# A change to a kernel

A Trainium2 kernel in raw Bass. Each change is traced through the code before it is run; then its result is given, and at the end why.

## The inputs

From the reference program:

~~~python
D_MODEL = 1024
BATCH = 1
SEQ = 512
DEPTH = 1
HG_HEADS = 8
HG_DK = 128
HG_DV = D_MODEL // HG_HEADS
HG_CHUNK = 64
RET_HEADS = 8
RET_DV = D_MODEL // RET_HEADS
RET_DK = RET_DV // 2
RET_CHUNK = 128
ROPE_BASE = 10000.0
EPS = 1e-6
HG_Q = HG_HEADS * HG_DK
HG_V = HG_HEADS * HG_DV
RET_Q = RET_HEADS * RET_DK
RET_V = RET_HEADS * RET_DV
SPLITS = [HG_Q, HG_Q, HG_V, HG_V, RET_Q, RET_Q, RET_V, RET_V, D_MODEL, D_MODEL]
D_IN = sum(SPLITS)
DEPTH_2 = 2
N_A_LAYERS = DEPTH_2 // 2
N_B_LAYERS = DEPTH_2 - N_A_LAYERS
CONV_WIDTH = 31
HEAD_DIM = 64
N_HEADS = D_MODEL // HEAD_DIM
N_KV_HEADS = N_HEADS // 4
GROUP = N_HEADS // N_KV_HEADS
WINDOW = 128
BLOCK = 128
N_BUCKETS = 32
MAX_DISTANCE = 128
D_FF = -(-8 * D_MODEL // (3 * 256)) * 256
NEG_INF = -1e30
_drawn_inputs = setup_inputs
def setup_inputs(seed=0):
    out = dict(first_inputs(seed))
    for name, value in second_inputs(seed + 1).items():
        if name != "x":
            out[name + "_2"] = value
    return out
def setup_inputs(seed=0):
    import zlib
    import numpy as np
    out = dict(_drawn_inputs(seed))
    spreads = {}
    factors = {'norm_g': 3.268,
     'b_ada': 3.12,
     'hg_lb_logits': 7.003,
     'hg_norm_g': 8.0,
     'ret_norm_g': 8.0,
     'conv_b_pw1_2': 3.627,
     'conv_ln_b_2': 3.868,
     'norm_kv_2': 4.274,
     'sinks_2': 8.0}
    for name, (base, spread) in spreads.items():
        noise = np.random.default_rng([zlib.crc32(name.encode()), seed]).standard_normal(out[name].shape)
        drawn = base * np.exp(spread * noise) if base else spread * noise
        out[name] = __import__('jax').numpy.asarray(drawn.astype(out[name].dtype))
    for name, factor in factors.items():
        out[name] = (out[name] * factor).astype(out[name].dtype)
    return out
~~~

## The kernel

This version passes the check below. Parts that the changes do not touch are left out, as marked.

~~~python
from contextlib import ExitStack
import numpy as np
import concourse.bass as bass
from concourse import mybir
F32 = mybir.dt.float32
F32R = mybir.dt.float32r
I32 = mybir.dt.int32
ACT = mybir.ActivationFunctionType
ALU = mybir.AluOpType
AX_X = mybir.AxisListType.X
P = 128
T = 512
# ... lines 13 to 26 left out
FF_PARTS = (8, 8, 6)
MIXED_PARTS = 2
def ff_order():
    order, starts = [], [sum(FF_PARTS[:part]) for part in range(len(FF_PARTS))]
    for part, n in enumerate(FF_PARTS):
# ... lines 32 to 35 left out
FF_ORDER, FF_STARTS = ff_order()
FF_PAIRS = len(FF_ORDER)
FF_MIXES = sum(FF_PARTS[:MIXED_PARTS]) // 2
HALF = KC // 2
TH = T // 2
PAIRED = tuple(c + h * HALF for c in range(HALF) for h in range(2))
# ... lines 42 to 62 left out
    done, bank, last, order, runs, n = {c: 0 for c in DVE_CHUNKS}, {}, {}, [], [], 0
# ... lines 64 to 85 left out
GROUP = P // FOLD
# ... lines 87 to 96 left out
    for layer in range(2):
# ... lines 98 to 121 left out
class Steps:
    def __init__(self, eng, sem):
        self.eng, self.sem = eng, sem
# ... lines 125 to 130 left out
    def mark(self, ins):
        ins.then_inc(self.sem, 1)
        self.local += 1
        return self.local
    def wait(self, local=None):
        v = self.base + (self.local if local is None else local)
        self.eng.wait_ge(self.sem, v if self.i is None else self.i * self.per + v)
    def done(self, ins):
        self.mark(ins)
        self.wait()
def program(nc, weights, ada_in, xT, x_turned, vec_in, sinks_in, rel_in, ret_tab, lvl_in, eye_in, tri_in, hot_in, ident_in, taps_in,
            rel_scratch, glu_scratch, outT):
    ctx = ExitStack()
    with ctx:
        def sb(name, shape, dt=F32, where=ctx):
            return where.enter_context(nc.sbuf_tensor(name, shape, dt))
        def sem(name):
            return ctx.enter_context(nc.semaphore(name))
# ... lines 149 to 154 left out
        xa_mix = sb("xa_mix", [P, 4, HALF, 2, TH], F32R, where=xa_mem)
# ... lines 156 to 172 left out
        sq = sb("sq", [P, 2, T])
        lnv = sb("lnv", [P, T])
        rstd = sb("rstd", [P, T])
        hbuf = sb("hbuf", [P, 4, T])
        sink = sb("sink", [P, AH])
        sink_neg = sb("sink_neg", [P, AH])
        first = ExitStack()
# ... lines 180 to 219 left out
        second = ExitStack()
# ... lines 221 to 226 left out
        res = sb("res", [P, KC, T], where=second)
# ... lines 228 to 268 left out
        gps = ctx.enter_context(nc.psum_tensor("gps", [P, SLOTS, T], F32))
        aps = ctx.enter_context(nc.psum_tensor("aps", [P, 4, T], F32))
# ... lines 271 to 276 left out
        evicted = [sem(f"evicted{j}") for j in range(SLOTS)]
# ... lines 278 to 292 left out
        made = sem("made")
# ... lines 294 to 371 left out
        block_high = sem("block_high")
        block_ready = sem("block_ready")
        mix_made = sem("mix_made")
        mix_high = sem("mix_high")
        mix_ready = sem("mix_ready")
        silu_ready = sem("silu_ready")
# ... lines 378 to 384 stand in the diff
        half_added = sem("half_added")
        y_ready = sem("y_ready")
        out_done = sem("out_done")
        def vcol(name, c=0):
            return vec[:, VEC[name] + c:VEC[name] + c + 1]
        def vdyn(name, c):
# ... lines 391 to 409 left out
        products = [hbuf[:, 0, :], hbuf[:, 1, :], hbuf[:, 2, :], sq[:, 0, :], sq[:, 1, :]]
# ... lines 411 to 420 left out
        FIRST_SQUARES = [sq[:, 0, :], sq[:, 1, :]] + [hbuf[:, n, :] for n in range(4)]
        HALVES = (slice(0, TH), slice(TH, T))
        LAST_ROWS = [(c, HALVES[0]) for c in range(KC - 2)] + [(c, slice(0, T)) for c in range(KC - 2, KC)] + [(c, HALVES[1]) for c in range(KC - 2)]
        LAST_BANKS = (gps[:, 3, 0:TH], gps[:, 0, TH:])
        X_MIX, X_CONV_IN, X_PW2, X_KV, X_Q = range(5)
        UP_SUM, UP_ROW, GATE_ROW = ((aps[:, 2, 0:TH], gps[:, 2, 0:TH]), (aps[:, 3, 0:TH], gps[:, 3, 0:TH]), (gps[:, 0, :], gps[:, 1, :]))
        UP_ROWS = (aps[:, 2:4, 0:TH], gps[:, 2:4, 0:TH])
        NORM_BANK = gps[:, 1, :]
        MIX_BANKS, BLOCK_BANKS = aps[:, 0:2, :], aps[:, 2:4, :]
        MIX_T2, MIX_T3, MIX_T1, MIX_T4 = (MIX_BANKS[:, n // 2, n % 2 * TH:(n % 2 + 1) * TH] for n in range(4))
        SQUARES = [sq[:, 0, :], sq[:, 1, :]] + [squares[:, n, :] for n in range(5)] + [hbuf[:, 0, :]]
        def staged(f):
            return gps[:, 0:2, :] if f % FF_PAIRS == 0 else aps[:, 0:2, :]
        def block_bank(c):
            return hbuf[:, 2, :] if c == KC - 2 else BLOCK_BANKS[:, c % 2, :]
        def halves(ap):
            return ap.rearrange("p (a t) -> p a t", a=2)
        def blocks_of(w, s, sums=None):
            a, b = w[:, 2 * s, :], w[:, 2 * s + 1, :]
            made = {} if sums is None else {f"sum{n}": sums[:, s, at, :] for at, n in enumerate((1, 2, 4))}
            return {"w11": a[:, 0:T], "w12": a[:, T:], "diff": b[:, 0:T], "w22": b[:, T:], **made}
        hidden_mix = (xa_mix, xb_mix)
        def hid_single(m):
            at = 3 * 4 * TH if m == 0 else 4 * TH + (m - 1) * 2 * TH
            return (hid_bottom if m == 0 else hid_top)[:, at:at + 2 * TH].rearrange("p (h t) -> p h t", h=2)
        def hid_double(m):
            at = m * 4 * TH if m < 3 else 0
            return (hid_bottom if m < 3 else hid_top)[:, at:at + 4 * TH].rearrange("p (b h t) -> p b h t", b=2, h=2)
        def hid_mix(layer, m, h):
            return hidden_mix[layer][:, :, m, h, :].rearrange("p (a b) t -> p a b t", a=2)
# ... lines 451 to 456 stand in the diff
        U_KEYS = 7
        U_SC = (8, 9)
        U_STATE = 10
        U_AV = ((11, 12), (22, 23))
        U_NORM = ((13, 14), (24, 25))
# ... lines 462 to 464 left out
        def _(sp):
# ... lines 466 to 512 left out
            def ffn(layer):
                f0, up, down = layer * FF_PAIRS, START[f"up{layer}"], START[f"down{layer}"]
                loads(up, up + 1)
                for m in range(FF_PAIRS // 2):
                    loads_behind_sums(up + 1 + m, f0 + 2 * m)
# ... lines 518 to 527 left out
        def _(pool):
            TT = nc.gpsimd.tensor_tensor
            for j in range(SLOTS):
                pool.sem_inc(lo_ready[j], 1)
            def w_low(I, j):
                pool.wait_ge(hi_ready[j], I + 1)
                TT(w_lo[:, j, :], w_raw[:, j, :], w_hi[:, j, :].bitcast(F32), ALU.subtract).then_inc(lo_ready[j], 1)
            for j in range(3):
                w_low(0, j)
            with pool.Fori(0, PAIRS) as p:
                def head_low(e, r):
                    pool.wait_ge(osq_high, p * 4 + (2 * e + r + 1))
                    TT(osq_lo[:, r, :], hbuf[:, 2 + r, :], osq_hi[:, r, :].bitcast(F32), ALU.subtract).then_inc(osq_low, 1)
# ... lines 541 to 548 left out
            TT(lead_lo, mixed[:, 0, :], lead_hi.bitcast(F32), ALU.subtract).then_inc(lead_ready, 1)
# ... lines 550 to 555 left out
            def tap(i):
# ... lines 557 to 560 left out
                if c == SHARED_CHUNK and k == SHARED_AT:
                    pool.wait_ge(conv_done, TAPS_END.index(c) + 1)
# ... lines 563 to 579 left out
            pool.wait_ge(conv_done, TAPS_END.index(DVE_CHUNKS[0]) + 1)
# ... lines 581 to 584 left out
            pool.sem_inc(diff_low, 1)
# ... lines 586 to 589 left out
            def pair_low(I, f, s):
                raw, hi, lo = blocks_of(w_raw, s), blocks_of(w_hi, s, sum_hi), blocks_of(w_lo, s, sum_lo)
                pool.wait_ge(hi_ready[2 * s], I + 1)
                TT(lo["w11"], raw["w11"], hi["w11"].bitcast(F32), ALU.subtract).then_inc(first_low, 1)
                pool.wait_ge(raw_in[2 * s + 1], I * 16 + 16)
                pool.wait_ge(diff_low, f + 1)
                TT(diff[:], raw["w11"], raw["diff"], ALU.subtract).then_inc(diff_made, 1)
                TT(lo["w12"], raw["w12"], hi["w12"].bitcast(F32), ALU.subtract).then_inc(lo_ready[2 * s], 1)
                pool.wait_ge(diff_high, f + 1)
                TT(lo["diff"], diff[:], hi["diff"].bitcast(F32), ALU.subtract).then_inc(diff_low, 1)
                pool.wait_ge(hi_ready[2 * s + 1], I + 1)
                TT(lo["w22"], raw["w22"], hi["w22"].bitcast(F32), ALU.subtract).then_inc(lo_ready[2 * s + 1], 1)
# ... lines 602 to 607 left out
            def ffn(layer):
                f0, up, down = layer * FF_PAIRS, START[f"up{layer}"], START[f"down{layer}"]
# ... lines 610 to 623 left out
        def _(act):
            own = Steps(act, act_own)
            def w_high(I, j):
                act.wait_ge(raw_in[j], I * 16 + 16)
                act.wait_ge(tile_done[j], I + 1)
                nc.scalar.copy(w_hi[:, j, :], w_raw[:, j, :]).then_inc(hi_ready[j], 1)
# ... lines 630 to 786 left out
            for c in range(KC):
                if c in (0, KC - 1):
                    act.wait_ge(mixed_ready, 2 * PAIRS + (0 if c == 0 else 1))
                nc.scalar.copy(xa_hi[:, c, :], mixed[:, c, :]).then_inc(m_hi, 1)
# ... lines 791 to 812 left out
            nc.scalar.activation(sq[:, 0, :], lnv[:], ACT.Exp, scale=-1.0).then_inc(rstd_ready, 1)
# ... lines 814 to 816 left out
            nc.scalar.activation(sq[:, 0, :], lnv[:], ACT.Exp, scale=-0.5).then_inc(second_ready, 1)
# ... lines 818 to 861 left out
            for c in range(KC):
                act.wait_ge(h_ready, KC + c + 1)
                nc.scalar.activation(xa_hi[:, c, :], hbuf[:, c % 4, :], ACT.Silu, bias=vcol("ln_b", c)).then_inc(xh_ready, 1)
                nc.scalar.activation(conv[:, c, :], hbuf[:, c % 4, :], ACT.Silu, bias=vcol("ln_b", c)).then_inc(silu_done, 1)
            raw, high = [blocks_of(w_raw, s) for s in range(2)], [blocks_of(w_hi, s, sum_hi) for s in range(2)]
            def first_row_high(I, s):
                act.wait_ge(raw_in[2 * s], I * 16 + 16)
                act.wait_ge(tile_done[2 * s], I + 1)
                nc.scalar.copy(w_hi[:, 2 * s, :], w_raw[:, 2 * s, :]).then_inc(hi_ready[2 * s], 1)
            def last_block_high(I, s):
                act.wait_ge(raw_in[2 * s + 1], I * 16 + 16)
                act.wait_ge(tile_done[2 * s + 1], I + 1)
                nc.scalar.copy(high[s]["w22"], raw[s]["w22"]).then_inc(hi_ready[2 * s + 1], 1)
            def sums_high(I, f, s):
                act.wait_ge(tile_done[2 * s + 1], I + 1)
                act.wait_ge(sum_made, 3 * f + 2)
                nc.scalar.copy(sum_hi[:, s, 0:2, :], staged(f)).then_inc(sum_high, 1)
            def last_sum_high(f, s):
                act.wait_ge(sum_made, 3 * f + 3)
                nc.scalar.copy(high[s]["sum4"], staged(f)[:, 0, :]).then_inc(sum_high, 1)
            def diff_to_high(I, f, s):
                act.wait_ge(diff_made, f + 1)
                act.wait_ge(tile_done[2 * s + 1], I + 1)
                nc.scalar.copy(high[s]["diff"], diff[:]).then_inc(diff_high, 1)
            def copied(f, step, dst, src):
                act.wait_ge(product_done, 4 * f + step)
                nc.scalar.copy(dst, src).then_inc(partial_copied, 1)
            def residual_mix(layer, phase, n, x_mix, first_ahead=0):
                gain = lambda c: vcol("norm_ffn", layer * KC + PAIRED[c])
                up, f0 = START[f"up{layer}"], layer * FF_PAIRS
                def scale(c):
# ... lines 893 to 898 left out
                    nc.scalar.mul(block_bank(c), res[:, PAIRED[c], :], gain(c)).then_inc(scaled, 1)
                def top_high(m):
                    nc.scalar.mul(x_blocks[:, 0, m, 0, :], res[:, PAIRED[2 * m], 0:TH], gain(2 * m)).then_inc(block_high, 1)
                def bottom_high(m):
                    nc.scalar.mul(x_blocks[:, 1:3, m, 0, :], halves(res[:, PAIRED[2 * m + 1], :]), gain(2 * m + 1)).then_inc(block_high, 1)
# ... lines 904 to 908 left out
                def mixes_high(m):
                    act.wait_ge(mix_made, HALF * layer + m + 1)
                    nc.scalar.copy(x_mix[:, :, m, 0, :], MIX_BANKS.rearrange("p a (b t) -> p (a b) t", t=TH)).then_inc(mix_high, 1)
                def square(c):
                    nc.scalar.activation(SQUARES[c], res[:, PAIRED[c], :], ACT.Square).then_inc(sq_ready, 1)
# ... lines 914 to 943 left out
                sums_high(up, f0, 0)
                last_block_high(up, 0)
                diff_to_high(up, f0, 0)
# ... lines 947 to 949 left out
                last_sum_high(f0, 0)
# ... lines 951 to 954 left out
                act.wait_ge(sum_low, 2 * f0 + 2)
                copied(f0, 1, GATE_ROW[0][:, 0:TH], UP_ROW[0])
                act.wait_ge(mix_made, HALF * layer + HALF)
                for n in range(2):
                    nc.scalar.copy(x_mix[:, 2 * n:2 * n + 2, HALF - 1, 0, :], halves(MIX_BANKS[:, n, :])).then_inc(mix_high, 1)
                square(7)
            residual_mix(0, "pw2", RMS_FF0, xb_mix, first_ahead=1)
            def ffn(layer, hidden, norm, n_next, gain=None, dst=None):
                f0, up, down = layer * FF_PAIRS, START[f"up{layer}"], START[f"down{layer}"]
# ... lines 964 to 981 stand in the diff
                    copied(f, 1, GATE_ROW[s][:, 0:TH], UP_ROW[s])
                for n in range(FF_PAIRS):
# ... lines 984 to 990 stand in the diff
                    else:
                        w_high(down, 0)
                    if kind == "up":
                        silu(up + (n - 1) // 2, 1 - s)
                    if n > 1:
                        first_copy(f, I, s)
# ... lines 997 to 1004 stand in the diff
                        sums_high(I1, f + 1, s1)
                    if more:
                        last_block_high(I1, s1)
                        diff_to_high(I1, f + 1, s1)
                    else:
                        w_high(down, 1)
                    copied(f, 4, GATE_ROW[s][:, TH:], UP_ROW[s])
                    if more:
                        last_sum_high(f + 1, s1)
                    if n == 0:
                        rms_finish(norm, bank=NORM_BANK)
# ... lines 1016 to 1028 stand in the diff
                    band = bass.AP(rel_scratch.tensor, P - 1, [[REACH, P], [P * (REACH + 1), AH], [1, BAND]])
                    act.dma_start(bias[:], band).then_inc(bias_in, 16)
                residual(f"down{layer}", n_next, gain, dst, chunks=KC - layer)
            ffn(0, xa_hi, RMS_FF0, RMS_ATTN, lambda c: vcol("norm_kv", c), xb_hi)
            I = START["kv"]
            ahead(I, 0)
# ... lines 1035 to 1043 left out
            act.sem_inc(tile_done[2], 1)
            ahead(I, 3)
            for t in range(NT):
                ins = nc.scalar.mul(vtok[:, t, :], gps[:, 2 + t // 2, (t % 2) * 2 * P:(t % 2 + 1) * 2 * P], r_col[:, 1, t:t + 1])
                if t % 2:
                    ins.then_inc(evicted[2 + t // 2], 1)
            def probs_out(c):
                for e in range(2):
                    hh = 2 * c + e
                    act.wait_ge(pt_full, hh + 1)
                    nc.scalar.copy(pT[:, e, 0:4, :], aps[:, 2 * e, :].rearrange("p (n t) -> p n t", t=P))
                    nc.scalar.copy(pT[:, e, 4:7, :], aps[:, 2 * e + 1, 0:3 * P].rearrange("p (n t) -> p n t", t=P))\
                      .then_inc(pt_ready, 1)
            def attention_high(c):
                act.wait_ge(o_full, c + 1)
                nc.scalar.copy(xb_hi[:, c, :], gps[:, c % SLOTS, :]).then_inc(o_hi, 1)
# ... lines 1060 to 1082 left out
            for h, cols in enumerate(HALVES):
                act.wait_ge(half_added, h + 1)
                nc.scalar.activation(sq[:, 1, cols], res[:, KC - 1, cols], ACT.Square).then_inc(sq_ready, 1)
                act.wait_ge(sum_done, SUMS[RMS_LAST] + h)
                own.done(nc.scalar.activation(lnv[:, cols], aps[:, h, cols], ACT.Ln, bias=eps_col[:], scale=1.0 / D))
                nc.scalar.activation(rstd[:, cols], lnv[:, cols], ACT.Exp, scale=-0.5).then_inc(rstd_ready, 1)
        @block.vector
        def _(dve):
            own = Steps(dve, dve_own)
            TT, TS, STT = nc.vector.tensor_tensor, nc.vector.tensor_scalar, nc.vector.scalar_tensor_tensor
# ... lines 1093 to 1096 left out
            for j in range(SLOTS):
                dve.sem_inc(evicted[j], 1)
                dve.sem_inc(taken[j], 1)
            dve.sem_inc(gates_used, 1)
            dve.sem_inc(mixed_ready, 1)
            dve.sem_inc(rows_free, 2)
            def x_build(src, gain, hi, lo):
                dve.wait_ge(rstd_ready, RMS_LN + 1)
                def h(c):
                    STT(by_tile(hbuf[:, c % 4, :]), by_tile(src[:, c, :]), gain(c), rows_of, ALU.mult, ALU.mult).then_inc(h_ready, 1)
                for c in range(3):
                    h(c)
                for c in range(KC):
                    dve.wait_ge(silu_done, c + 1)
                    TT(lo[:, c, :], src[:, c, :], hi[:, c, :].bitcast(F32), ALU.subtract).then_inc(x_ready, 1)
                    if c + 3 < KC:
                        h(c + 3)
            def gain_low(b, c, gain, hi, lo):
                dve.wait_ge(xh_ready, KC * b + c + 1)
                STT(lo[:, c, :], res[:, c, :], gain(c), hi[:, c, :].bitcast(F32), ALU.mult, ALU.subtract).then_inc(x_ready, 1)
            own.done(nc.vector.memset(lnv[:, 0:P], 1.0))
            TT(ones_r[:], lnv[:, 0:P], lnv[:, 0:P], ALU.mult)
            nc.vector.memset(eps_col[:], EPS).then_inc(made, 1)
# ... lines 1120 to 1125 left out
            TT(lbt[:, 0, :], l0, lbt[:, 2, :], ALU.subtract)
            TT(lbt[:, 1, :], l1, lbt[:, 2, :], ALU.subtract).then_inc(lb_shift, 1)
# ... lines 1128 to 1147 left out
            def scaled_input(c):
# ... lines 1149 to 1153 left out
                own.wait(gain_at[c])
                STT(hbuf[:, c % 4, :], x0[:, c, :], mix_gain[:, c:c + 1], rstd[:], ALU.mult, ALU.mult).then_inc(h_ready, 1)
# ... lines 1156 to 1173 left out
            with dve.Fori(0, PAIRS) as p:
# ... lines 1175 to 1186 left out
                def exponents(e, inside=None):
# ... lines 1188 to 1193 left out
                    TT(hbuf[:, 0, :].rearrange("p (e a s) -> p e a s", e=2, a=2), view(x, P - 1, [[P + 1, 2], [P, 2], [0, P]]),
                       x.rearrange("p (e a s) -> p e a s", e=2, a=2), ALU.subtract).then_inc(exps_ready, 1)
# ... lines 1196 to 1213 left out
                def carried(u, dst, order, decay=None):
                    b = bank(u)
                    own.done(nc.vector.tensor_copy(dst[:, 0, :], b[:, order[0] * P:(order[0] + 1) * P]))
                    for n in (1, 2):
                        more = b[:, order[n] * P:(order[n] + 1) * P]
                        if decay is None:
                            ins = TT(dst[:, n, :], more, dst[:, n - 1, :], ALU.add)
                        else:
                            ins = STT(dst[:, n, :], dst[:, n - 1, :], decay[n - 1], more, ALU.mult, ALU.add)
# ... lines 1223 to 1227 left out
                def near_levels(e):
                    u = U_LV[e]
                    for n, levels in enumerate(LEVEL_BANKS):
                        b = bank(u + n)
                        dve.sem_inc(passed, 1)
                        for m, level in enumerate(levels):
                            ins = nc.vector.copy_predicated(right(at_near[:], level), close(lvl_mask[:, level, :], level),
# ... lines 1235 to 1369 left out
            def residual(phase, n, scale=None, shift=None, build=None, double=False):
                def add_squares(m):
# ... lines 1372 to 1374 left out
                    ins = TT(lnv[:], sq[:, 0, :] if m == 1 else lnv[:], sq[:, m % 2, :], ALU.add)
                    if double:
                        total = hbuf[:, 2, :]
                        ins = TT(total, hbuf[:, 0, :] if m == 1 else total, hbuf[:, m % 2, :], ALU.add)
# ... lines 1379 to 1384 left out
                for c in range(KC):
# ... lines 1386 to 1392 left out
                    if scale is not None:
                        ins = STT(res[:, c, :], b, scale(c), res[:, c, :], ALU.mult, ALU.add)
                    elif shift is not None:
                        ins = STT(res[:, c, :], b, shift(c), res[:, c, :], ALU.add, ALU.add)
                    else:
                        ins = TT(res[:, c, :], b, res[:, c, :], ALU.add)
# ... lines 1399 to 1411 left out
            TT(lnv[:], rstd[:], sq[:, 0, :], ALU.mult).then_inc(both_ready, 1)
            dve.wait_ge(sq_ready, KC * RMS_FIRST + KC)
            def normed_residual(c):
                STT(res[:, c, :], res[:, c, :], vcol("final_g", c), rstd[:], ALU.mult, ALU.mult).then_inc(res_ready, 1)
            made_at = {}
            def taps(plan):
                for c, k, b, last in plan:
# ... lines 1419 to 1425 left out
                    else:
                        own.wait(made_at[c])
# ... lines 1428 to 1437 left out
            def gate(c, I, j, scaled_at):
                dve.wait_ge(sig_ready, c + 1)
                own.wait(scaled_at)
# ... lines 1441 to 1451 left out
            dve.wait_ge(conv_done, TAPS_END.index(PART_CHUNK) + 1)
# ... lines 1453 to 1468 left out
            def two_sums(I, f, s):
# ... lines 1470 to 1475 left out
                TT(second_sum(f), first_sum(f), raw[s]["w11"], ALU.subtract).then_inc(sum_made, 1)
            def sums_low(f, s):
                dve.wait_ge(sum_high, 2 * f + 1)
                TT(sum_lo[:, s, 0:2, :], staged(f), sum_hi[:, s, 0:2, :].bitcast(F32), ALU.subtract).then_inc(sum_low, 1)
            def last_sum(f, s):
                dve.wait_ge(sum_low, 2 * f + 1)
                TT(first_sum(f), raw[s]["w12"], second_sum(f), ALU.subtract).then_inc(sum_made, 1)
            def last_sum_low(f, s):
                dve.wait_ge(sum_high, 2 * f + 2)
                TT(last_low[s], first_sum(f), last_high[s].bitcast(F32), ALU.subtract).then_inc(sum_low, 1)
            def residual_mix(layer, phase, n, x_mix, shift=None):
                up, f0 = START[f"up{layer}"], layer * FF_PAIRS
                gain = lambda c: vcol("norm_ffn", layer * KC + PAIRED[c])
                second = lambda c: res[:, PAIRED[c], TH:]
                first = lambda c: res[:, PAIRED[c], 0:TH]
                made = {}
                def evict(c):
                    I, j, chunk = START[phase] + c // SLOTS, c % SLOTS, PAIRED[c]
                    b = full(I, j)
                    if shift is not None:
                        ins = STT(res[:, chunk, :], b, shift(chunk), res[:, chunk, :], ALU.add, ALU.add)
                    else:
                        ins = TT(res[:, chunk, :], b, res[:, chunk, :], ALU.add)
                    ins.then_inc(evicted[j], 1)
                def evicted_before(c):
                    dve.wait_ge(evicted[c % SLOTS], START[phase] + c // SLOTS + 2)
                def top_low(m):
                    dve.wait_ge(block_high, KC * layer + 2 * m + 1)
                    TT(x_blocks[:, 0, m, 1, :], block_bank(2 * m)[:, 0:TH], x_blocks[:, 0, m, 0, :].bitcast(F32), ALU.subtract).then_inc(block_ready, 1)
                def bottom_low(m):
# ... lines 1506 to 1508 left out
                    if m < HALF - 1:
                        ins = TT(x_blocks[:, 1:3, m, 1, :], halves(block_bank(c)), high, ALU.subtract)
                    else:
                        ins = STT(x_blocks[:, 1:3, m, 1, :], halves(res[:, PAIRED[c], :]), gain(c), high, ALU.mult, ALU.subtract)
                    ins.then_inc(block_ready, 1)
                def first_mix(m):
# ... lines 1515 to 1519 left out
                    made[m] = own.mark(STT(MIX_T1, second(c), gain(c), block_bank(c)[:, 0:TH], ALU.mult, ALU.subtract))
                def mix(m):
                    c = 2 * m + 1
                    evicted_before(c)
                    own.wait(made[m])
                    at = own.mark(STT(MIX_T2, second(c), gain(c), MIX_T1, ALU.mult, ALU.subtract))
                    STT(MIX_T3, second(c), gain(c), block_bank(c - 1)[:, TH:], ALU.mult, ALU.subtract)
                    own.wait(at)
                    STT(MIX_T4, first(c), gain(c), MIX_T2, ALU.mult, ALU.subtract).then_inc(mix_made, 1)
                def mix_low(m, first=0, last=HALF, step=1):
                    dve.wait_ge(mix_high, (HALF + 1) * layer + m + step)
                    mixes = MIX_BANKS.rearrange("p a (b t) -> p (a b) t", t=TH)[:, first:last]
                    TT(x_mix[:, first:last, m, 1, :], mixes, x_mix[:, first:last, m, 0, :].bitcast(F32), ALU.subtract).then_inc(mix_ready, 1)
# ... lines 1533 to 1554 left out
                two_sums(up, f0, 0)
                bottom_low(2)
                mix_low(2)
                sums_low(f0, 0)
                last_sum(f0, 0)
# ... lines 1560 to 1562 left out
                last_sum_low(f0, 0)
# ... lines 1564 to 1569 left out
                two_sums(up, f0 + 1, 1)
            residual_mix(0, "pw2", RMS_FF0, xb_mix, shift=lambda c: vcol("b_pw2", c))
            def ffn(layer, hidden_hi, hidden_lo, norm, n_next, build=None):
                f0, up, down = layer * FF_PAIRS, START[f"up{layer}"], START[f"down{layer}"]
                def rows_taken(s):
                    if s == 1:
                        for j in (2, 3):
                            dve.sem_inc(evicted[j], 1)
                def gate_and_up(n, part, k):
                    f, I, s = f0 + n, up + n // 2, n % 2
                    if n == 0:
                        dve.wait_ge(rstd_ready, norm + 1)
                    dve.wait_ge(tile_done[2 * s + 1], I + 2)
                    TT(sq[:, s, :], GATE_ROW[s], rstd[:], ALU.mult).then_inc(evicted[s], 1)
                    own.done(TT(UP_ROWS[s], UP_ROWS[s], halves(hbuf[:, 2 * s + 1, :]), ALU.add))
# ... lines 1585 to 1632 stand in the diff
                        down_added(n - 1, k)
                    if n == 0:
                        dve.wait_ge(sq_used, USED[norm] + KC - 2)
# ... lines 1636 to 1654 stand in the diff
                gain_low(X_Q, c, lambda c: vcol("norm_mix", KC + c), xa_hi, xa_lo)
            dve.wait_ge(rstd_ready, RMS_ATTN + 1)
            for j in range(2):
                TT(kT[:, j, :], full(START["kv"], j), rstd[:], ALU.mult).then_inc(evicted[j], 1)
            TS(sink_neg[:], sink[:], -1.0, None, ALU.mult)
            dve.wait_ge(bias_in, 16)
            def queries(c):
                STT(qT[:, c % 2, :], full(START["q"] + c // SLOTS, c % SLOTS), -HD ** -0.5, rstd[:], ALU.mult, ALU.mult)\
# ... lines 1663 to 1683 left out
            def attention_low(c):
                dve.wait_ge(o_hi, c + 1)
                TT(xb_lo[:, c, :], gps[:, c % SLOTS, :], xb_hi[:, c, :].bitcast(F32), ALU.subtract).then_inc(o_lo, 1)
# ... lines 1687 to 1700 left out
            for n, (c, cols) in enumerate(LAST_ROWS):
# ... lines 1702 to 1704 left out
                STT(y[:, c, cols], res[:, c, cols], vcol("norm_final", c), rstd[:, cols], ALU.mult, ALU.mult).then_inc(y_ready, 1)
# ... lines 1706 to 1708 left out
        def _(pe):
            mm = nc.tensor.matmul
            for j in range(SLOTS):
                pe.sem_inc(tile_done[j], 1)
# ... lines 1713 to 1777 left out
            def sum_squares(n, c):
                pe.wait_ge(sq_ready, KC * n + c + 1)
                mm(aps[:, 0, :], ones[:], sq[:, c % 2, :], start=c == 0, stop=c == KC - 1).then_inc(sum_done, 1)
# ... lines 1781 to 1797 left out
            pe.wait_ge(made, 1)
# ... lines 1799 to 2006 left out
            def column_sums(out, src, first, last):
                for g in range(NT):
                    ins = mm(out[g * GROUP:(g + 1) * GROUP, 0:P], ones[:, 0:GROUP], src[:, g * P:(g + 1) * P], start=first, stop=last)
                return ins
            def to_rows(src):
                for g in range(NT):
                    rows = slice(g * GROUP, (g + 1) * GROUP)
                    ins = mm(aps[:, g, g * P:(g + 1) * P], fold[rows, :], src[rows, :], start=True, stop=True)
# ... lines 2015 to 2039 left out
            for c in TAPS_END:
                if c not in (DVE_CHUNKS[0], SHARED_CHUNK, PART_CHUNK):
                    pe.wait_ge(conv_done, TAPS_END.index(c) + 1)
# ... lines 2043 to 2049 left out
            for c in range(KC):
# ... lines 2051 to 2053 left out
                column_sums(gps[:, 0, :], sq[:, c % 2, :], c == 0, c == KC - 1).then_inc(sum_done, 1)
# ... lines 2055 to 2066 left out
            def hidden_inputs(layer):
                mix = hidden_mix[layer]
                return {"w11": lambda k, h: hid_single(k)[:, h, :], "w12": lambda k, h: hid_double(k)[:, 0, h, :],
                        "sum4": lambda k, h: hid_double(k)[:, 1, h, :], "sum1": lambda k, h: mix[:, 0, k, h, :],
                        "diff": lambda k, h: mix[:, 1, k, h, :], "w22": lambda k, h: mix[:, 2, k, h, :],
                        "sum2": lambda k, h: mix[:, 3, k, h, :]}
            def seven_products(f, I, s, x, lead=None):
                def input_made(name, k):
                    if name == "w11":
                        pe.wait_ge(block_ready, KC * lead + 2 * k + 1)
                    elif name in ("w12", "sum4"):
# ... lines 2078 to 2090 left out
                pe.wait_ge(rows_free, f + 1)
# ... lines 2092 to 2111 left out
                product("w12", GATE_ROW[s][:, 0:TH]).then_inc(tile_done[2 * s], 1)
# ... lines 2113 to 2118 left out
                product("sum4", GATE_ROW[s][:, TH:]).then_inc(tile_done[2 * s + 1], 1)
            def ffn(layer_n, norm, x_mix, hidden):
                f0, up, down = layer_n * FF_PAIRS, START[f"up{layer_n}"], START[f"down{layer_n}"]
                x, own_x = normed_inputs(x_mix), hidden_inputs(layer_n)
                def quads(first, last):
                    with pe.Fori(first, last) as i:
                        for s in range(2):
                            seven_products(i * 2 + (f0 + s), i + up, s, x)
                seven_products(f0, up, 0, x, lead=layer_n)
                pe.wait_ge(evicted[1], up + 1)
                sum_running(norm, bank=NORM_BANK, last_square=SQUARES[KC - 1])
                seven_products(f0 + 1, up, 1, x)
                at = 1
                for part in range(MIXED_PARTS):
                    lead_down, last_down = (FF_ORDER.index(("down", part, m)) for m in (0, KC // 2 - 1))
# ... lines 2134 to 2147 stand in the diff
                for c in range(2, KC - layer_n):
                    dense(down + c // SLOTS, c % SLOTS, hidden, n)
            ffn(0, RMS_FF0, xb_mix, xa)
            I = START["kv"]
            for j in range(2):
                dense(I, j, xb, operand=x_wait(X_KV) if j == 0 else None)
# ... lines 2154 to 2240 left out
            def sum_last(h):
                pe.wait_ge(sq_ready, KC * RMS_LAST + KC + h)
                mm(aps[:, h, HALVES[h]], ones[:], sq[:, 1, HALVES[h]], start=False, stop=True).then_inc(sum_done, 1)
# ... lines 2244 to 2284 left out
    for layer in range(2):
# ... lines 2286 to 2290 left out
        for kind, part, k in FF_ORDER:
# ... lines 2292 to 2350 left out
def kernel(**inputs):
# ... lines 2352 to 2375 left out
    aps = {k: nc.dram_tensor(f"{k}_dram", v.shape, mybir.dt.from_np(v.dtype), kind="ExternalInput").ap()
# ... lines 2377 to 2383 left out
~~~

## The check

Each version is built for the chip and then run in the instruction-level simulator with its race detector on. The run must end, and the outputs must be finite and agree with the reference within bounds. A version can fail by a data race, a semaphore race, a deadlock, NaN or inf, wrong values, a read of memory that it has not written, or a refusal by the build. The simulator fills memory that was never written with NaN and refuses most reads of bytes that still belong to an earlier tile.

## Change 1, to the kernel above

~~~diff
--- before.py
+++ after.py
@@ -378,7 +378,8 @@
         rows_free = sem("rows_free")
         hid_high = sem("hid_high")
         hid_low = sem("hid_low")
-        hid_mixed = sem("hid_mixed")
+        row_ready = sem("row_ready")
+        row_copied = sem("row_copied")
         hid_mix_high = sem("hid_mix_high")
         hid_mix_low = sem("hid_mix_low")
         half_done = sem("half_done")
@@ -451,6 +452,8 @@
         hid_rows = hbuf[:, 0:4:2, :].rearrange("p a (b t) -> p a b t", b=2)
         def hidden_at(layer, part, k):
             return layer * FF_CHUNKS + FF_STARTS[part] + k
+        def mixed_at(layer, part, k):
+            return layer * 2 * FF_MIXES + FF_STARTS[part] + k
         def mixes_before(layer, part):
             return layer * FF_MIXES + FF_STARTS[part] // 2
         U_LV = (0, 15)
@@ -964,18 +967,27 @@
                 def silu(I, s):
                     act.wait_ge(evicted[s], I + 2)
                     nc.scalar.activation(sq[:, s, :], sq[:, s, :], ACT.Silu).then_inc(silu_ready, 1)
-                def hidden_high(f, part, k):
-                    row = hbuf[:, 2 * (k % 2), :]
+                def row_copy(s, part, k):
+                    mixes = mixes_before(layer, part) + k // 2
+                    if mixes > 0:
+                        act.wait_ge(hid_mix_low, mixes)
+                    nc.scalar.copy(halves(hbuf[:, 0, :]), UP_ROWS[s]).then_inc(row_copied, 1)
+                def hidden_high(s, part, k):
+                    act.wait_ge(row_ready, hidden_at(layer, part, k) + 1)
+                    if part >= MIXED_PARTS:
+                        nc.scalar.copy(halves(hidden[:, k, :]), UP_ROWS[s]).then_inc(hid_high, 1)
+                    elif k % 2 == 1:
+                        nc.scalar.copy(hid_double(k // 2)[:, :, 0, :], UP_ROWS[s]).then_inc(hid_high, 1)
+                    elif part > 0 and k == 0:
+                        row_copy(s, part, k)
+                    else:
+                        row_copy(s, part, k)
+                        act.wait_ge(row_copied, mixes_before(layer, part) + k // 2 + 1)
+                        nc.scalar.copy(hid_single(k // 2)[:, 0, :], hbuf[:, 0, 0:TH]).then_inc(hid_high, 1)
+                def early_high():
+                    nc.scalar.copy(hid_single(0)[:, 0, :], hbuf[:, 0, 0:TH]).then_inc(hid_high, 1)
+                def hidden_mix_high(f, part, m):
                     act.wait_ge(rows_free, f + 3)
-                    if part >= MIXED_PARTS:
-                        ins = nc.scalar.copy(hidden[:, k, :], row)
-                    elif k % 2 == 0:
-                        ins = nc.scalar.copy(hid_single(k // 2)[:, 0, :], row[:, 0:TH])
-                    else:
-                        ins = nc.scalar.copy(hid_double(k // 2)[:, :, 0, :], halves(row))
-                    ins.then_inc(hid_high, 1)
-                def hidden_mix_high(part, m):
-                    act.wait_ge(hid_mixed, mixes_before(layer, part) + m + 1)
                     nc.scalar.copy(hid_mix(layer, m, 0), hid_rows).then_inc(hid_mix_high, 1)
                 def first_copy(f, I, s):
                     act.wait_ge(evicted[s], I + 1)
@@ -984,7 +996,6 @@
                     f, I, s = f0 + n, up + n // 2, n % 2
                     I1, s1 = up + (n + 1) // 2, (n + 1) % 2
                     kind, part, k = FF_ORDER[n - 1] if n else (None, None, None)
-                    early = kind == "up" and k == 0 and part > 0
                     more = n + 1 < FF_PAIRS
                     if more:
                         first_row_high(I1, s1)
@@ -997,8 +1008,8 @@
                     if more and n > 0:
                         sums_high(I1, f + 1, s1)
                     copied(f, 2, hbuf[:, 2 * s + 1, TH:], UP_SUM[s])
-                    if kind == "up" and not early:
-                        hidden_high(f - 1, part, k)
+                    if kind == "up":
+                        hidden_high(1 - s, part, k)
                     copied(f, 3, hbuf[:, 2 * s + 1, 0:TH], UP_ROW[s])
                     if n == 0:
                         act.wait_ge(sq_used, USED[norm] + 4)
@@ -1016,13 +1027,14 @@
                         first_copy(f + 1, I1, s1)
                     if kind == "down" and k == KC // 2 - 1:
                         act.wait_ge(tile_done[2 * (1 - s) + 1], up + (n - 1) // 2 + 2)
-                        hidden_high(f0 + FF_ORDER.index(("up", part + 1, 0)), part + 1, 0)
+                        if part + 1 < MIXED_PARTS:
+                            early_high()
                     if kind == "up" and part < MIXED_PARTS and k % 2 == 1:
-                        hidden_mix_high(part, k // 2)
+                        hidden_mix_high(f - 1, part, k // 2)
                 kind, part, k = FF_ORDER[-1]
                 w_high(down, 2)
                 silu(I, s)
-                hidden_high(f, part, k)
+                hidden_high(s, part, k)
                 if layer == 0:
                     act.wait_ge(tile_done[3], down + 1)
                     act.wait_ge(rel_out, 16)
@@ -1585,48 +1597,60 @@
                     if part >= MIXED_PARTS:
                         own.done(TT(UP_ROWS[s], UP_ROWS[s], halves(rstd[:]), ALU.mult))
                     dve.wait_ge(silu_ready, hidden_at(layer, part, k) + 1)
-                    TT(halves(hbuf[:, 2 * s, :]), UP_ROWS[s], halves(sq[:, s, :]), ALU.mult).then_inc(rows_free, 1)
-                    rows_taken(s)
+                    TT(UP_ROWS[s], UP_ROWS[s], halves(sq[:, s, :]), ALU.mult).then_inc(row_ready, 1)
                 def down_added(n, m):
                     I, s = up + n // 2, n % 2
                     dve.wait_ge(tile_done[2 * s + 1], I + 2)
                     summed = own.mark(TT(UP_ROWS[s], UP_ROWS[s], halves(hbuf[:, 2 * s + 1, :]), ALU.add))
-                    first = own.mark(TT(sq[:, s, :], GATE_ROW[s], rstd[:], ALU.mult))
-                    dve.sem_inc(evicted[s], 1)
+                    first = own.mark(TT(GATE_ROW[s], GATE_ROW[s], rstd[:], ALU.mult))
                     own.wait(summed)
                     second = own.mark(TT(UP_ROWS[s], UP_ROWS[s], halves(rstd[:]), ALU.mult))
                     own.wait(first)
-                    TT(res[:, 2 * m, :], sq[:, s, :], res[:, 2 * m, :], ALU.add)
+                    TT(res[:, 2 * m, :], GATE_ROW[s], res[:, 2 * m, :], ALU.add).then_inc(evicted[s], 1)
                     own.wait(second)
                     TT(halves(res[:, 2 * m + 1, :]), UP_ROWS[s], halves(res[:, 2 * m + 1, :]), ALU.add).then_inc(rows_free, 1)
                     rows_taken(s)
                 made = {}
-                def hidden_low(part, k):
-                    even, odd = hbuf[:, 0, :], hbuf[:, 2, :]
-                    row, m = (even, odd)[k % 2], k // 2
-                    dve.wait_ge(hid_high, hidden_at(layer, part, k) + 1)
+                even, odd = hbuf[:, 0, :], hbuf[:, 2, :]
+                def high_at(part, k):
+                    return hidden_at(layer, part, k) + 1
+                def hidden_low(s, part, k):
+                    first, second = UP_ROWS[s][:, 0, :], UP_ROWS[s][:, 1, :]
                     if part >= MIXED_PARTS:
-                        TT(hidden_lo[:, k, :], row, hidden_hi[:, k, :].bitcast(F32), ALU.subtract).then_inc(hid_low, 1)
-                    elif k % 2 == 0:
-                        one = hid_single(m)
-                        TT(one[:, 1, :], row[:, 0:TH], one[:, 0, :].bitcast(F32), ALU.subtract).then_inc(hid_low, 1)
-                        dve.wait_ge(hid_low, hidden_at(layer, part, k) + 1)
-                        made["t1"] = own.mark(TT(even[:, 0:TH], even[:, TH:], even[:, 0:TH], ALU.subtract))
+                        dve.wait_ge(hid_high, high_at(part, k))
+                        TT(halves(hidden_lo[:, k, :]), UP_ROWS[s], halves(hidden_hi[:, k, :]).bitcast(F32), ALU.subtract).then_inc(rows_free, 1)
+                    elif k % 2 == 1:
+                        two = hid_double(k // 2)
+                        dve.wait_ge(hid_high, high_at(part, k))
+                        TT(two[:, :, 1, :], UP_ROWS[s], two[:, :, 0, :].bitcast(F32), ALU.subtract).then_inc(hid_low, 1)
+                        own.wait(made["t1"])
+                        third = own.mark(TT(odd[:, TH:], second, even[:, 0:TH], ALU.subtract))
+                        TT(even[:, TH:], second, even[:, TH:], ALU.subtract)
+                        own.wait(third)
+                        TT(odd[:, 0:TH], first, odd[:, TH:], ALU.subtract).then_inc(rows_free, 1)
+                    elif part > 0 and k == 0:
+                        dve.wait_ge(row_copied, mixes_before(layer, part) + 1)
+                        dve.sem_inc(rows_free, 1)
                     else:
-                        two = hid_double(m)
+                        one = hid_single(k // 2)
+                        dve.wait_ge(hid_high, high_at(part, k))
+                        TT(one[:, 1, :], first, one[:, 0, :].bitcast(F32), ALU.subtract).then_inc(hid_low, 1)
+                        made["t1"] = own.mark(TT(even[:, 0:TH], second, even[:, 0:TH], ALU.subtract))
                         own.wait(made["t1"])
-                        own.mark(TT(even[:, TH:], odd[:, TH:], even[:, TH:], ALU.subtract))
-                        TT(two[:, :, 1, :], halves(row), two[:, :, 0, :].bitcast(F32), ALU.subtract).then_inc(hid_low, 1)
-                        dve.wait_ge(hid_low, hidden_at(layer, part, k) + 1)
-                        own.done(TT(odd[:, TH:], odd[:, TH:], even[:, 0:TH], ALU.subtract))
-                        TT(odd[:, 0:TH], odd[:, 0:TH], odd[:, TH:], ALU.subtract).then_inc(hid_mixed, 1)
+                        dve.sem_inc(rows_free, 1)
+                    rows_taken(s)
                 def hidden_mix_low(part, m):
                     dve.wait_ge(hid_mix_high, mixes_before(layer, part) + m + 1)
                     TT(hid_mix(layer, m, 1), hid_rows, hid_mix(layer, m, 0).bitcast(F32), ALU.subtract).then_inc(hid_mix_low, 1)
+                def early_low(part):
+                    one = hid_single(0)
+                    dve.wait_ge(hid_high, high_at(part, 0))
+                    TT(one[:, 1, :], even[:, 0:TH], one[:, 0, :].bitcast(F32), ALU.subtract).then_inc(hid_low, 1)
+                    dve.wait_ge(hid_low, mixed_at(layer, part, 0) + 1)
+                    made["t1"] = own.mark(TT(even[:, 0:TH], even[:, TH:], even[:, 0:TH], ALU.subtract))
                 for n in range(FF_PAIRS):
                     f, s = f0 + n, n % 2
                     kind, part, k = FF_ORDER[n - 1] if n else (None, None, None)
-                    early = kind == "up" and k == 0 and part > 0
                     if kind == "up":
                         gate_and_up(n - 1, part, k)
                     if kind == "down":
@@ -1636,19 +1660,20 @@
                     if n + 1 < FF_PAIRS:
                         sums_low(f + 1, 1 - s)
                         last_sum(f + 1, 1 - s)
-                    if kind == "up" and not early:
-                        hidden_low(part, k)
+                    if kind == "up":
+                        hidden_low(1 - s, part, k)
                     if n + 1 < FF_PAIRS:
                         last_sum_low(f + 1, 1 - s)
                     if n + 2 < FF_PAIRS:
                         two_sums(up + (n + 2) // 2, f + 2, s)
                     if kind == "down" and k == KC // 2 - 1:
-                        hidden_low(part + 1, 0)
+                        if part + 1 < MIXED_PARTS:
+                            early_low(part + 1)
                     if kind == "up" and part < MIXED_PARTS and k % 2 == 1:
                         hidden_mix_low(part, k // 2)
                 kind, part, k = FF_ORDER[-1]
                 gate_and_up(FF_PAIRS - 1, part, k)
-                hidden_low(part, k)
+                hidden_low((FF_PAIRS - 1) % 2, part, k)
                 residual(f"down{layer}", n_next, build=build)
             ffn(0, xa_hi, xa_lo, RMS_FF0, RMS_ATTN, (X_KV, lambda c: vcol("norm_kv", c), xb_hi, xb_lo))
             for c in range(KC):
@@ -2134,14 +2159,14 @@
                     quads(at, lead_down // 2)
                     for n in range(lead_down // 2 * 2, last_down // 2 * 2 + 2):
                         if n == lead_down:
-                            pe.wait_ge(hid_low, hidden_at(layer_n, part + 1, 0))
+                            pe.wait_ge(hid_low, mixed_at(layer_n, part + 1, 0))
                             pe.wait_ge(hid_mix_low, mixes_before(layer_n, part + 1))
                         kind, _, _ = FF_ORDER[n]
                         seven_products(f0 + n, up + n // 2, n % 2, own_x if kind == "down" else x)
                     at = last_down // 2 + 1
                 quads(at, FF_PAIRS // 2)
                 n = FF_PARTS[-1]
-                ready_k = lambda k: pe.wait_ge(hid_low, hidden_at(layer_n, MIXED_PARTS, k) + 1)
+                ready_k = lambda k: pe.wait_ge(rows_free, f0 + FF_ORDER.index(("up", MIXED_PARTS, k)) + 3)
                 for k0, k1 in ((0, n - 1), (n - 1, n)):
                     for j in range(2):
                         dense(down, j, hidden, n, ready_k if j == 0 else None, part=(k0, k1))
~~~

### Trace

1. The hunks in order.
- Semaphores: `hid_mixed` goes; `row_ready` and `row_copied` come.
- `mixed_at` counts 16 per layer (2*FF_MIXES, with FF_MIXES = 8).
- ACT: `row_copy` copies PSUM `UP_ROWS[s]` to hbuf 0. `hidden_high` reads PSUM and waits `row_ready`. `early_high` is new. `hidden_mix_high` waits `rows_free` f+3.
- ACT loop: `early` goes. Every up calls `hidden_high(1 - s, part, k)`, and the call after the last down becomes `early_high()` only if `part + 1 < MIXED_PARTS`. The tail call uses s.
- DVE: the row stays in `UP_ROWS`. `down_added` keeps its gate product in `GATE_ROW[s]`. `hidden_low` reads PSUM and increments `rows_free` last. `early_low` is new.
- DVE loop and tail: same pattern as ACT.
- PE: the down wait on `hid_low` uses `mixed_at`; `ready_k` waits `rows_free`.

2. Counts of `hid_low`. Part 0 gives 8. Part 1 gives 7 from k=1..7 and one from `early_low`, so 16 per layer. PE waits `mixed_at(part+1, 0)` = 8, then 16, and in layer 1 24, then 32. `early_low` waits `mixed_at(layer,1,0)+1` = 9, which its own increment supplies. Closed.

3. Counts of `row_copied`. Even k of parts 0 and 1 gives 1..4 and 5..8 per layer. At part 1 k=0 DVE waits `mixes_before + 1` = 5, the fifth copy. At k=4 of part 0 ACT waits 0+2+1 = 3, the third. `hid_high` for (2,0) is number 17, and sixteen precede it, `early_high` included. Closed.

4. `rows_free` starts at 2 and rises once per pair, so finished pair g gives g+3. `hidden_mix_high(f - 1, ...)` waits f+2, exactly pair f-1, whose last increment is on `TT(odd[:, 0:TH], first, odd[:, TH:], ...)`. The even[:, TH:] write precedes that on the strict-FIFO Vector queue. `ready_k` waits index+3. For the last up, index 29, that is 32, raised by the TT that writes `hidden_lo` after its wait on `hid_high`; both halves are covered. Closed.

5. Can hbuf 0 be overwritten early? `row_copy` waits `hid_mix_low` at the number of earlier mixes, so the previous mix's high and low reads are over. During downs only hbuf 1 and 3 are read by `down_added`, so hbuf 0 of (1,0) lasts until `early_high`. The first copy has no such wait, but `row_ready` follows `rstd_ready`, which needs the square sum from `SQUARES[7]` = hbuf 0. Closed.

6. Operands. `TT(GATE_ROW[s], GATE_ROW[s], rstd[:])`, `TT(one[:, 1, :], first, ...)` and `TT(odd[:, TH:], second, even...)` each have one PSUM tensor input and write fp32 or SBUF. The Trainium skill on PSUM allows one PSUM tensor input per VectorE instruction. ACT reads `UP_ROWS[s]` before DVE, which waits on `hid_high` or `row_copied`; DVE's intervening sums use banks 0 and 1 of aps. PE cannot reach these banks before `rows_free`. `rows_taken` may fire before the TT completes, but PE has the `rows_free` wait first, also ahead of the c >= 2 tiles. Closed.

7. Deadlock. `hidden_high` comes after `copied(f, 2, ...)`, which needs two product steps of pair f. PE's pair f needs `rows_free` f+1, given by pair f-2. DVE's wait on `hid_high` therefore depends only on work already admitted. Closed.

8. When is (up,2,0) written now? Lines 32 to 35, the order itself, are left out. The old ACT code, after down(1,3), called `hidden_high(f0 + FF_ORDER.index(("up", 2, 0)), 2, 0)`, which waited `rows_free` index+3, and DVE at the same place waited `hid_high` for it. Had (up,2,0) come after down(1,3), both engines would have waited for a pair neither had processed. The passing order must therefore place it before down(1,3). The natural order is up(1,1..7) at 13..19, up(2,0) at 20, down(1,0..3) at 21..24, 30 pairs in all. The PE wait at `lead_down` for all of part 1 agrees.

9. What does (2,0) now write? At n=21 ACT takes `nc.scalar.copy(halves(hidden[:, k, :]), UP_ROWS[s])` with k=0. In layer 0 `hidden` is `xa_hi`. DVE then writes `hidden_lo[:, 0, :]` = `xa_lo[:, 0, :]`. The removed path had ACT wait `tile_done[2 * (1 - s) + 1]` of the last down first. Now only `row_ready` and product step 2 of pair 21 precede the write.

10. Are those bytes in use? Down pairs 21..24 read `mix[:, 0..3, k, h, :]` of `hidden_mix[0]` = `xa_mix`, shape [4, 4, 2, 256], 8192 columns, allocated `where=xa_mem`. `xa_hi` and `xa_lo` are [8, 512] each, together also 8192. Their allocation lines are left out, so the overlay is inferred. A separate `xa_mix` and `xb_mix` would add 64 KiB to weights 48, xa and xb 64, `res` 16, `hbuf`, `sq`, `lnv` and `rstd` 16, which is 208 KiB before the blocks, sums and products. The Trainium skill on SBUF gives about 208 KiB usable. The overlay is the only reading that fits, and the `tile_done` wait after the last down serves it.

11. With `xa_hi` at the start, `xa_hi[:, 0, :]` is columns 0..511 = `mix[:, 0, 0]`, the sum1 operand of k=0, and `xa_lo[:, 0, :]` is columns 4096..4607 = `mix[:, 2, 0]`, the w22 operand. All 8192 columns are live, so another placement would still hit an operand. Pair 21 runs five products besides w12 and sum4, in lines left out. ACT waits only `product_done` 4f+2 through `copied`, and DVE's write has only `hid_high` behind it. The w22 product has no order against DVE's write, so w22 of pair 21 is very likely read while it is overwritten.

12. Even if pair 21 had consumed both, pair 22 waits `rows_free` f+1 = 23, reached when pair 20 has been processed, so after the overwrite. It would multiply part 1's down weights by part 2's row: wrong values. Layer 1 repeats this with `xb_hi` over `xb_mix`.

13. Weighing: counts, PSUM use and the part 1 early path hold. The fault is the part 2 k=0 row, no longer held back until part 1's downs finish. The detector should meet unordered PE reads and ACT or DVE writes at pair 21 before any output is compared; wrong values rank second. The unseen overlay and product order leave some doubt. A data race is forecast.

Verdict before the run: it fails with a data race (chance of passing: 12 in 100).

### Result

The version read memory that it had not written, or went out of bounds.

~~~text
RuntimeError: Attempt to read data for sbuf tensor xa_mix (id: 11) accessed memory that's potentially conflicting with
  - xa_hi (line 146, 
~~~

## Trying a fix

Steps 8 to 12 already found this fault. The message's `xa_mix (id: 11)` is the operand tensor of step 10, and `xa_hi (line 146,` is step 9's destination, named through the `sb` helper. The message is cut after that, so the reading instruction stays unnamed.

~~~diff
--- before.py
+++ after.py
@@ -975,5 +975,5 @@
                 def hidden_high(s, part, k):
                     act.wait_ge(row_ready, hidden_at(layer, part, k) + 1)
-                    if part >= MIXED_PARTS:
+                    if part >= MIXED_PARTS and k > 0:
                         nc.scalar.copy(halves(hidden[:, k, :]), UP_ROWS[s]).then_inc(hid_high, 1)
                     elif k % 2 == 1:
@@ -983,8 +983,12 @@
                     else:
                         row_copy(s, part, k)
-                        act.wait_ge(row_copied, mixes_before(layer, part) + k // 2 + 1)
+                        act.wait_ge(row_copied, mixes_before(layer, part) + layer + k // 2 + 1)
                         nc.scalar.copy(hid_single(k // 2)[:, 0, :], hbuf[:, 0, 0:TH]).then_inc(hid_high, 1)
-                def early_high():
-                    nc.scalar.copy(hid_single(0)[:, 0, :], hbuf[:, 0, 0:TH]).then_inc(hid_high, 1)
+                def early_high(part):
+                    if part >= MIXED_PARTS:
+                        ins = nc.scalar.copy(hidden[:, 0, :], hbuf[:, 0, :])
+                    else:
+                        ins = nc.scalar.copy(hid_single(0)[:, 0, :], hbuf[:, 0, 0:TH])
+                    ins.then_inc(hid_high, 1)
                 def hidden_mix_high(f, part, m):
                     act.wait_ge(rows_free, f + 3)
@@ -1028,6 +1032,5 @@
                     if kind == "down" and k == KC // 2 - 1:
                         act.wait_ge(tile_done[2 * (1 - s) + 1], up + (n - 1) // 2 + 2)
-                        if part + 1 < MIXED_PARTS:
-                            early_high()
+                        early_high(part + 1)
                     if kind == "up" and part < MIXED_PARTS and k % 2 == 1:
                         hidden_mix_high(f - 1, part, k // 2)
@@ -1617,5 +1620,5 @@
                 def hidden_low(s, part, k):
                     first, second = UP_ROWS[s][:, 0, :], UP_ROWS[s][:, 1, :]
-                    if part >= MIXED_PARTS:
+                    if part >= MIXED_PARTS and k > 0:
                         dve.wait_ge(hid_high, high_at(part, k))
                         TT(halves(hidden_lo[:, k, :]), UP_ROWS[s], halves(hidden_hi[:, k, :]).bitcast(F32), ALU.subtract).then_inc(rows_free, 1)
@@ -1630,5 +1633,5 @@
                         TT(odd[:, 0:TH], first, odd[:, TH:], ALU.subtract).then_inc(rows_free, 1)
                     elif part > 0 and k == 0:
-                        dve.wait_ge(row_copied, mixes_before(layer, part) + 1)
+                        dve.wait_ge(row_copied, mixes_before(layer, part) + layer + 1)
                         dve.sem_inc(rows_free, 1)
                     else:
@@ -1646,4 +1649,7 @@
                     one = hid_single(0)
                     dve.wait_ge(hid_high, high_at(part, 0))
+                    if part >= MIXED_PARTS:
+                        TT(hidden_lo[:, 0, :], even, hidden_hi[:, 0, :].bitcast(F32), ALU.subtract)
+                        return
                     TT(one[:, 1, :], even[:, 0:TH], one[:, 0, :].bitcast(F32), ALU.subtract).then_inc(hid_low, 1)
                     dve.wait_ge(hid_low, mixed_at(layer, part, 0) + 1)
@@ -1668,6 +1674,5 @@
                         two_sums(up + (n + 2) // 2, f + 2, s)
                     if kind == "down" and k == KC // 2 - 1:
-                        if part + 1 < MIXED_PARTS:
-                            early_low(part + 1)
+                        early_low(part + 1)
                     if kind == "up" and part < MIXED_PARTS and k % 2 == 1:
                         hidden_mix_low(part, k // 2)
@@ -2167,5 +2172,5 @@
                 quads(at, FF_PAIRS // 2)
                 n = FF_PARTS[-1]
-                ready_k = lambda k: pe.wait_ge(rows_free, f0 + FF_ORDER.index(("up", MIXED_PARTS, k)) + 3)
+                ready_k = lambda k: pe.wait_ge(rows_free, f0 + FF_ORDER.index(("up", MIXED_PARTS, max(k, 1))) + 3)
                 for k0, k1 in ((0, n - 1), (n - 1, n)):
                     for j in range(2):
~~~

Row (2,0) now waits in hbuf 0, and `early_high` and `early_low` store it only after the last down's `tile_done`. `row_copied` now rises 9 times per layer, which `+ layer` absorbs; `hid_high` stays at 22 and `hid_low` at 16. The new low write has no increment of its own, so PE depends on (2,1)'s later `rows_free` on the same Vector queue. Left-out lines and a hidden second fault are the remaining risks; a pass is the likelier outcome. Chance of passing: 80 in 100.

The patched version passed the check.

The pass confirms that holding row (2,0) in hbuf 0 until the part 1 downs finish removes the refused read; the patched version was not run on a chip. It cures the fault. What it gives up is the immediate store of that one row from PSUM. The `max(k, 1)` hunk likely adds no order: `pe.wait_ge(rows_free, f + 1)` for pair 29 already asks for more. No run tested it alone.

## Why change 1 failed

The rule: a write into bytes that two tensors share must be ordered after the last read of the old contents. The check refuses most reads made through one name after the other has taken the bytes.

The passing kernel held this row in hbuf until ACT's `tile_done` wait after the last down, and DVE's write followed ACT's through `hid_high`. Dropping `early` took the row out from behind that wait. By the code a chip would multiply clobbered operands, so harm is expected there; not run.

The trace in hindsight. Steps 8 to 12 reached the cause; step 13 gave it the wrong class. Step 12 had shown that pair 22's wait is met only "after the overwrite", so its read is ordered behind the write on every schedule. Yet the step drew only "wrong values" from it, and step 13 put the possible overlap at pair 21 first: "The detector should meet unordered PE reads and ACT or DVE writes at pair 21".

It was assumed that an overwritten overlay can show only as a race or as bad numbers. The check states that the simulator "refuses most reads of bytes that still belong to an earlier tile", and `xa_mix` and `xa_hi` are separate names with separate owners. Taking a read ordered behind the write as a refused read would have given the reported class, a refused read of another tensor's bytes. Whether pair 21 also races is not shown by the message; the patched version orders both writes behind the last down, so it has neither fault. The counts of `hid_low`, `row_copied` and `rows_free` in steps 2 to 4 hold for the failing version.

To carry over. When a change moves a write earlier into a tensor that overlays another still in use, look for a later read through the other name. If a semaphore orders that read after the write, this check, for most reads, refuses it as another tensor's bytes, before any value is compared. The write is safe only when it is ordered after the last such read.
